# A change to a kernel

A Trainium2 kernel in raw Bass. Each change is traced through the code before it is run; then its result is given, and at the end why.

## The inputs

From the reference program:

~~~python
D_MODEL = 1024
BATCH = 1
SEQ = 256
DEPTH = 1
HEAD_DIM = 64
RMS_EPS = 1e-6
NEG_INF = -1e30
ATTN_SCALE = HEAD_DIM ** -0.5
POOL_WIDTH = 512
POOL_GROUPS = 4
POOL_GROUP_DIM = POOL_WIDTH // POOL_GROUPS
POOL_WINDOWS = (2, 4, 8, 16)
SWA_Q_HEADS = 8
SWA_KV_HEADS = 2
SWA_GROUP = SWA_Q_HEADS // SWA_KV_HEADS
SWA_WINDOW = 128
SWA_BLOCK = 128
SWA_WIDTH = SWA_Q_HEADS * HEAD_DIM
SWA_KV_WIDTH = SWA_KV_HEADS * HEAD_DIM
MOBA_HEADS = 8
MOBA_BLOCK = 256
MOBA_TOPK = 3
MOBA_Q_CHUNK = 64
MOBA_WIDTH = MOBA_HEADS * HEAD_DIM
N_BRANCH = 3
IN_SIZES = (POOL_WIDTH, POOL_WIDTH,
            SWA_WIDTH, SWA_KV_WIDTH, SWA_KV_WIDTH, SWA_WIDTH,
            MOBA_WIDTH, MOBA_WIDTH, MOBA_WIDTH, MOBA_WIDTH,
            N_BRANCH * D_MODEL)
IN_WIDTH = sum(IN_SIZES)
DEPTH_2 = 2
CHUNK = 64
LEFT_CHUNKS = 8
BAND_CHUNKS = LEFT_CHUNKS + 1
BAND = BAND_CHUNKS * CHUNK
MIX_WIDTH = D_MODEL
RWKV_WIDTH = MIX_WIDTH // 2
ATT_WIDTH = MIX_WIDTH - RWKV_WIDTH
DECAY_LORA = 64
def setup_inputs(seed=0):
    out = dict(first_inputs(seed))
    for name, value in second_inputs(seed + 1).items():
        if name != "x":
            out[name + "_2"] = value
    return out
def setup_inputs(seed=0):
    import zlib
    import numpy as np
    out = dict(_drawn_inputs(seed))
    spreads = {}
    factors = {'sink_logits': 8.0,
     'l0_a0_2': 3.565,
     'l0_k_k_2': 4.249,
     'l0_lnx_b_2': 6.618,
     'l1_pw1_b_2': 6.966,
     'l1_dw_b_2': 3.564,
     'l1_ln_b_2': 7.48,
     'l1_pw2_b_2': 4.721}
    for name, (base, spread) in spreads.items():
        noise = np.random.default_rng([zlib.crc32(name.encode()), seed]).standard_normal(out[name].shape)
        drawn = base * np.exp(spread * noise) if base else spread * noise
        out[name] = __import__('jax').numpy.asarray(drawn.astype(out[name].dtype))
    for name, factor in factors.items():
        out[name] = (out[name] * factor).astype(out[name].dtype)
    return out
~~~

## The kernel

This version passes the check below. Parts that the changes do not touch are left out, as marked.

~~~python
from contextlib import ExitStack
import math
import numpy as np
import concourse.bass as bass
from concourse import mybir
F32 = mybir.dt.float32
F32R = mybir.dt.float32r
ALU = mybir.AluOpType
ACT = mybir.ActivationFunctionType
AX_X = mybir.AxisListType.X
P = 128
T = 256
NT = T // P
DM = 1024
KC = DM // P
HD = 64
# ... lines 17 to 20 left out
C = 32
# ... lines 22 to 27 left out
UCOLS = 288
# ... lines 29 to 31 left out
Q2, K2, V2 = 1792, 2304, 2816
def shape_constants():
    names, parts, at = {}, [], 0
# ... lines 35 to 66 left out
CONST, NKEEP, CONSTS = shape_constants()
# ... lines 68 to 74 left out
for _name, _k in VECS:
    VROW[_name] = NVROWS
    NVROWS += _k
# ... lines 78 to 83 stand in the diff
        self.turn = 0
    def use(self, name, bank=None):
        if bank is None:
            bank = self.turn
            self.turn ^= 1
        assert name not in self.uses
        self.uses[name] = (bank, self.count[bank])
        self.count[bank] += 1
        return name
    def unit(self, kind, w, row, col, last):
        self.units.append((kind, w, row, col))
        self.done[len(self.units) - 1] = last
def plan():
# ... lines 97 to 100 left out
    def t_units(tag, w, col, n):
        for i in range(n):
            s.unit("T", w, 0, col + 256 * i, s.use(f"{tag}{i}"))
    def nat_units(tag, w, col, banks):
        s.unit("N", w, 0, col, None)
        for b, bank in enumerate(banks):
# ... lines 107 to 135 left out
    for m, w in enumerate(("w_proj_a", "w_proj_b", "w_proj_c")):
        t_units(f"g{m}_", "w_in", GATES + m * DM, 4)
        for i in range(2):
            s.use(f"pr{m}_{2 * i}", 6)
            s.unit("TH", w, 0, 512 * i, s.use(f"pr{m}_{2 * i + 1}", 7))
# ... lines 141 to 163 stand in the diff
        s.use(f"sae{c}", 2), s.use(f"sao{c}", 3)
        if c < NCH - 1:
            s.use(f"st{c}", 1)
# ... lines 167 to 204 left out
RW_ORDER = (6, 2, 3, 0, 1, 4, 5)
# ... lines 206 to 209 left out
def build(nc, A, consts_d, ext_d, out_d):
    PL = plan()
# ... lines 212 to 222 left out
    with ctx:
        def sb(name, shape, dt=F32):
            return ctx.enter_context(nc.sbuf_tensor(name, shape, dt))
        sems = {}
        def E(name):
            if name not in sems:
                sems[name] = ctx.enter_context(nc.semaphore(name))
            return sems[name]
# ... lines 231 to 233 left out
        with ExitStack() as y_ctx:
            yh = y_ctx.enter_context(nc.sbuf_tensor("yh", [P, 12, T], F32R))
            yl = y_ctx.enter_context(nc.sbuf_tensor("yl", [P, 12, T], F32R))
# ... lines 237 to 243 left out
        ptb = sb("ptb", [P, 2, 384])
        ytmp = sb("ytmp", [P, 2, 512])
        extra_t = sb("extra_t", [P, 2, 512])
        thb = sb("thb", [P, 2, 514])
        with ExitStack() as split_ctx:
            xh = split_ctx.enter_context(nc.sbuf_tensor("xh", [P, KC, T], F32R))
            xl = split_ctx.enter_context(nc.sbuf_tensor("xl", [P, KC, T], F32R))
        over = sb("over", [P, 2 * KC * T])
        NSLOT = 13
        arena = sb("arena", [P, NSLOT * 1024])
# ... lines 254 to 257 left out
        ident = const("ident")
        at = CONST["mask_swa"][0]
        unfold = cst[:, at:at + 4 * P]
        def slot(n, count=1):
            return arena[:, n * 1024:(n + count) * 1024]
        def oslot(n, count=1):
            return over[:, n * 1024:(n + count) * 1024]
        def chunks(ap):
            return ap.rearrange("p (c t) -> p c t", t=T)
        def tiles(ap):
            return ap.rearrange("p (s n) -> p s n", s=NT)
        def vcol(name, i=0):
            return vt[:, VROW[name] + i:VROW[name] + i + 1]
# ... lines 271 to 282 left out
        sz = [chunks(slot(2 + m)) for m in range(3)]
# ... lines 284 to 294 left out
        dwrows = arena[:, 6 * 1024 + P:6 * 1024 + 3 * P]
        absent_tap = dwrows[96:128, P + 96:2 * P]
        scratch = slot(11, 2)
        gained = slot(1, 2)
        SSG = small[:, 122:126]
        R12 = small[:, 126:128]
        gfin = slot(5)
        band = arena[:, 4096:6144].rearrange("p (h m) -> p h m", h=8)
        extr = arena[0:8, 3 * 1024:3 * 1024 + 384]
        rT, kT, vT = chunks(slot(0)), chunks(slot(1)), chunks(slot(2))
        xwa, xg = arena[:, 3072:3072 + T], arena[:, 3072 + T:3072 + 2 * T]
        q2, k2, v2 = chunks(slot(7)), chunks(slot(8)), tiles(slot(12))
        keep = slot(9)
        lora = arena[:, 10240:10240 + 1536].rearrange("p (m n) -> p m n", m=3)
        def spare(low, c):
            return yover[:, (12 * low + c) * T:(12 * low + c + 4) * T]
# ... lines 311 to 324 stand in the diff
        def S(c):
            place = extra_t if c < 4 else over[:, 2048:3072].rearrange("p (i n) -> p i n", i=2)
            return place[:, (c % 4) // 2, (c % 2) * 256:(c % 2) * 256 + 256]
        SA = tiles(slot(4))
# ... lines 329 to 336 left out
        def shifted(i):
            at = 5120 + (i % 3) * 8 * UCOLS
# ... lines 339 to 343 left out
        def bank(name):
            return banks[:, PL.uses[name][0], :]
        def wait_full(eng, name):
            b, n = PL.uses[name]
            eng.wait_ge(filled[b], n + 1)
        def wait_empty(eng, name):
            b, n = PL.uses[name]
            eng.wait_ge(emptied[b], n + 1)
        def full(name):
            return filled[PL.uses[name][0]]
        def empty(name):
            return emptied[PL.uses[name][0]]
# ... lines 356 to 360 left out
        def head_views(a):
            kind, h = divmod(a, 8)
            hp, pair = HD * (h % 2), h // 2
# ... lines 364 to 369 left out
        def combo_cols(g):
            tt, par = divmod(g, 2)
# ... lines 372 to 374 left out
        def _(sp):
# ... lines 376 to 378 left out
            for n in range(NU):
                kind, w, r, c = UNITS[n]
                rows, cols = {"TH": (512, 512), "N": (512, 512), "D": (256, 1024)}.get(kind, (1024, 256))
# ... lines 382 to 429 left out
            nc.gpsimd.tensor_copy(extr[:, 257:384], extr[:, 256:257].broadcast_to([8, 127])).then_inc(E("rel_extended"), 1)
# ... lines 431 to 483 left out
        def _(act):
            chain = [0]
            unit = [0]
            ysplit = [0]
            def mark(ins):
                chain[0] += 1
                ins.then_inc(E("act_steps"), 1)
            def sync():
                act.wait_ge(E("act_steps"), chain[0])
# ... lines 493 to 499 left out
            def next_unit():
                split(unit[0] + 2)
                unit[0] += 1
            def copy_out(dst, name, cols=512, scale=1.0):
                wait_full(act, name)
                src = bank(name)[:, 0:cols]
                if len(dst.shape) == 3:
                    src = src.rearrange("p (a b) -> p a b", a=dst.shape[1])
                nc.scalar.activation(dst, src, ACT.Copy, scale=scale).then_inc(empty(name), 1)
# ... lines 509 to 523 left out
            def split_norm(tag):
                for q in range(4):
                    wait_full(act, f"{tag}_t{q}")
                    for i in range(2):
                        k = 2 * q + i
                        nc.scalar.activation(xh[:, k, :], bank(f"{tag}_t{q}")[:, i * T:(i + 1) * T], ACT.Copy,
                                             scale=vcol(GAIN[tag], k)).then_inc(E("norm_hi"), 1)
# ... lines 531 to 535 left out
            def split_y(chunk, n, use):
                k = ysplit[0]
                ysplit[0] += 1
                wait_empty(act, use)
                nc.scalar.activation(yh[:, chunk:chunk + n, :], chunks(ytmp[:, k % 2, 0:n * T]), ACT.Copy)\
                    .then_inc(E("y_hi"), 1)
            def exps(a):
                act.wait_ge(E("neg_max"), a + 1)
                k = a % 8
                m = NMAX[:, 2 * k:2 * k + 2]
                for i, (lo, hi) in enumerate(((0, P), (P, 384))):
                    nc.scalar.activation(att[:, a % 2, lo:hi], att[:, a % 2, lo:hi], ACT.Exp, bias=m[:, i:i + 1],
                                         accum_out=DEN[:, 2 * k + i:2 * k + i + 1]).then_inc(E("exp_done"), 1)
# ... lines 549 to 556 stand in the diff
                        if a >= 2:
# ... lines 558 to 575 stand in the diff
            split(0)
            copy_out(vt[:, 0:8], "vec0", 8)
# ... lines 578 to 589 left out
            nc.scalar.activation(vt[:, 8:NVROWS], bank("vec1")[:, 256 + 8:256 + NVROWS], ACT.Copy)\
                .then_inc(empty("vec1"), 1)
# ... lines 592 to 601 left out
            nc.scalar.activation(omu, vt[:, b:b + 14], ACT.Copy, scale=-1.0, bias=1.0).then_inc(E("vec_cols_ready"), 1)
# ... lines 603 to 611 left out
            for g in range(2):
                r = slice(g * HD, (g + 1) * HD)
                nc.scalar.activation(bk[r, g, :], bank("bkv")[r, 0:T], ACT.Copy).then_inc(E("keys_out"), 1)
            nc.scalar.activation(bvt, bank("bkv")[:, T:2 * T], ACT.Copy).then_inc(empty("bkv"), 1)
# ... lines 616 to 621 left out
            def step():
                s = next(heads, None)
# ... lines 624 to 630 stand in the diff
                if i == 0:
                    copy_out(bv, "bv", 256)
# ... lines 633 to 646 left out
            for m in range(3):
                for i in range(4):
# ... lines 649 to 654 left out
                    nc.scalar.activation(gate[:, 2 * i:2 * i + 2, :], chunks(bank(name)), ACT.Tanh, scale=0.5)\
                        .then_inc(empty(name), 1)
# ... lines 657 to 659 left out
            for k in range(8):
                act.wait_ge(E("merged"), k // 2 + 1)
                nc.scalar.activation(xh[:, k, :], merged[:, k, :], ACT.Copy, scale=0.5).then_inc(E("merged_hi"), 1)
            for _ in range(3):
# ... lines 664 to 682 stand in the diff
                    wait_empty(act, f"rw{RW_ORDER[n - 2]}")
# ... lines 684 to 690 stand in the diff
                    nc.scalar.activation(xg, xg, ACT.Tanh, scale=0.5).then_inc(E("xg_tanh"), 1)
                elif n == 1:
                    for tag, dst, bias in (("z", LD, HW0), ("a", aT, HA0)):
                        for i in range(2):
                            wait_full(act, f"{tag}{i}")
                            for j in range(2):
# ... lines 697 to 699 left out
                                if j:
                                    ins.then_inc(empty(f"{tag}{i}"), 1)
# ... lines 702 to 705 left out
                elif n == 2:
# ... lines 707 to 711 left out
                    nc.scalar.activation(rk, kk, ACT.Square).then_inc(E("kk_squares"), 1)
                elif n == 3:
                    wait_full(act, "kn")
                    nc.scalar.activation(rk[:, 0:T], bank("kn")[:, 0:T], ACT.Sqrt).then_inc(empty("kn"), 1)
                elif n == 5:
                    act.wait_ge(E("prev_log"), 1)
                    nc.scalar.activation(Pc, Lc, ACT.Exp).then_inc(E("decay_exps"), 1)
# ... lines 719 to 732 stand in the diff
                        ts = tset[g % 2]
                        use = f"{name}_{g}"
                        if name == "AV":
                            wait_full(act, use)
                            tt, par = divmod(g, 2)
                            nc.scalar.activation(Z[:, 1, tt, par::2, :],
                                                 bank(use)[:, 0:256].rearrange("p (h d) -> p h d", h=4), ACT.Copy)\
# ... lines 740 to 745 stand in the diff
            def half(t):
                return slice(t * P, (t + 1) * P)
            def group_squares(t):
                wait_empty(act, f"gm{t}")
                nc.scalar.activation(ysq[:, :, half(t)], centred[:, :, half(t)], ACT.Square).then_inc(E("gn_squares"), 1)
            def group_deviation(t):
                wait_full(act, f"gv{t}")
                nc.scalar.activation(group_sd[:, half(t)], bank(f"gv{t}")[:, 0:P], ACT.Sqrt, scale=1.0 / HD, bias=EPSG)\
                    .then_inc(empty(f"gv{t}"), 1)
# ... lines 755 to 760 left out
            for t in range(NT):
                act.wait_ge(E("rwkv_out"), t + 1)
                nc.scalar.activation(yh[:, 0:4, half(t)], centred[:, :, half(t)], ACT.Copy).then_inc(E("rwkv_hi"), 1)
# ... lines 764 to 838 left out
        def _(dve):
            chain = [0]
            unit = [0]
            ysplit = [0]
            def mark(ins):
                chain[0] += 1
                ins.then_inc(E("dve_steps"), 1)
                return chain[0]
            def sync(n=None):
                dve.wait_ge(E("dve_steps"), n or chain[0])
# ... lines 849 to 856 left out
            def next_unit():
                split(unit[0] + 2)
                unit[0] += 1
# ... lines 860 to 904 left out
            def split_y(chunk, n):
                k = ysplit[0]
                ysplit[0] += 1
                dve.wait_ge(E("y_hi"), k + 1)
                nc.vector.tensor_tensor(yl[:, chunk:chunk + n, :], chunks(ytmp[:, k % 2, 0:n * T]),
                                        yh[:, chunk:chunk + n, :].bitcast(F32), ALU.subtract).then_inc(E("y_lo"), 1)
            def scores(a):
# ... lines 912 to 916 left out
                src = bank(f"sc{a}")
# ... lines 918 to 921 left out
                else:
# ... lines 923 to 925 left out
                    nc.vector.scalar_tensor_tensor(out=buf[:, P:384], in0=src[:, P:384], scalar=SCALE,
                                                   in1=b[:, T - 1::-1], op0=ALU.mult, op1=ALU.add)\
                        .then_inc(empty(f"sc{a}"), 1)
# ... lines 929 to 938 left out
            def probabilities(a):
# ... lines 940 to 942 left out
                if a < 8:
                    mark(nc.vector.tensor_tensor(den, den, ES[:, 2 * k:2 * k + 2], ALU.add))
                    sync()
                mark(nc.vector.reciprocal(den, den))
                sync()
# ... lines 948 to 971 stand in the diff
            scale_rows()
            split(0)
# ... lines 974 to 981 left out
            for i in range(2):
                wait_full(dve, f"mix{i}")
                for j in range(2):
# ... lines 985 to 988 left out
                    if j:
                        ins.then_inc(empty(f"mix{i}"), 1)
# ... lines 991 to 1015 left out
            for m in range(3):
# ... lines 1017 to 1019 left out
                for i in range(2):
                    for j in range(2):
# ... lines 1022 to 1025 left out
                        dst = merged[:, 2 * q:2 * q + 2, :] if m == 0 else chunks(thb[:, q % 2, 0:512])
# ... lines 1027 to 1077 left out
            split_norm("n2")
            norms[0] += 1
            dve.wait_ge(E("rstd_ready"), norms[0])
# ... lines 1081 to 1091 stand in the diff
                    c = 2 * u + j
                    dst = (rT, kT, vT)[c // 4][:, c % 4, :] if c < 12 else (xwa, xg)[c - 12]
                    ins = nc.vector.scalar_tensor_tensor(
                        out=dst, in0=bank(name)[:, j * T:(j + 1) * T], scalar=omu[:, c:c + 1],
                        in1=thb[:, n % 2, 257 * j:257 * j + T], op0=ALU.mult, op1=ALU.add)
                    if j:
# ... lines 1098 to 1107 stand in the diff
                elif n == 2:
                    wait_empty(dve, "z0")
                    wait_empty(dve, "z1")
                    mark(nc.vector.tensor_scalar(LD, LD, 1.0, -0.5 * DECAY, ALU.add, ALU.mult))
# ... lines 1112 to 1116 left out
                    nc.vector.tensor_tensor_scan(Lc, keep, LD, 0.0, ALU.mult, ALU.add).then_inc(E("cumulated"), 1)
                elif n == 3:
                    dve.wait_ge(E("cumulated"), 1)
                    nc.vector.tensor_tensor(Pprev, Lc, LD, ALU.subtract).then_inc(E("prev_log"), 1)
                    wait_empty(dve, "kn")
                    mark(nc.vector.tensor_scalar(rk[:, 0:T], rk[:, 0:T], 1e-12, None, ALU.max))
                    sync()
                    nc.vector.reciprocal(rk[:, 0:T], rk[:, 0:T]).then_inc(E("key_norms"), 1)
                elif n == 5:
                    for i in range(2):
                        h = slice(512 * i, 512 * i + 512)
# ... lines 1128 to 1176 stand in the diff
                return ap.rearrange("p (h t) -> p h t", h=4)
            def masked(dst, use, mask, last=True):
                m = const(mask).rearrange("p (o t) -> p o t", o=1).broadcast_to([P, 4, P])
                ins = nc.vector.tensor_tensor(four(dst), four(bank(use)), m, ALU.mult)
                if last:
# ... lines 1182 to 1189 stand in the diff
                        use = f"{name}_{g}"
                        ts = tset[g % 2]
                        wait_full(dve, use)
                        if name == "GN":
# ... lines 1194 to 1199 left out
                            nc.vector.tensor_tensor(four(ts[4]), four(ts[0]), idb, ALU.add).then_inc(E("series_begun"), 1)
# ... lines 1201 to 1204 left out
                        elif name == "D2":
                            nc.vector.tensor_copy(ts[3], bank(use)).then_inc(empty(use), 1)
                        elif name in ("X2", "X4", "X8"):
# ... lines 1208 to 1211 left out
                            nc.vector.tensor_tensor(ts[4], ts[4], bank(use), ALU.add).then_inc(empty(use), 1)
                        elif name == "ZZ":
                            tt, par = divmod(g, 2)
                            wait_empty(dve, f"Z1_{g}")
                            nc.vector.tensor_tensor(Z[:, :, tt, par::2, :].rearrange("p w h d -> p h w d"),
# ... lines 1217 to 1222 stand in the diff
            def heads_of(ap):
                return ap.rearrange("p (h d) -> p h d", d=HD)
            for c in range(NCH):
                tt, pb = c // 4, 32 * (c % 4)
# ... lines 1227 to 1233 left out
                for par in range(2):
                    use = f"sa{'eo'[par]}{c}"
                    wait_full(dve, use)
                    nc.vector.tensor_tensor(heads_of(SA[pb:pb + C, tt, :])[:, par::2, :], heads_of(bank(use)[pb:pb + C, 0:T]),
                                            Z[pb:pb + C, 1, tt, par::2, :], ALU.add).then_inc(empty(use), 1)
                upto = const("upinc32").rearrange("p (o t) -> p o t", o=1).broadcast_to([P, 2, P])
                for par in range(2):
                    use = f"pr{'eo'[par]}{c}"
                    wait_full(dve, use)
                    at = 512 * (c // 2 % 2) + T * (c % 2)
# ... lines 1244 to 1250 left out
            def half(ap, t):
# ... lines 1252 to 1383 left out
        def _(pe):
            mm = nc.tensor.matmul
            seen = [0] * 8
            unit = [0]
            def take(name):
                b, n = PL.uses[name]
                assert n == seen[b], name
                seen[b] += 1
                if n:
                    pe.wait_ge(emptied[b], n)
                return bank(name)
            def give(ins, name):
                ins.then_inc(full(name), 1)
# ... lines 1397 to 1415 left out
            def t_unit(name, source=None, halves=False):
                u = unit[0]
                arrived(u)
                h, l = w_views(u, 256)
                out = take(name)
                order = [(t, k) for t in range(2) for k in range(KC)]
                if halves:
                    order = [(t, 4 * i + k) for i in range(2) for t in range(2) for k in range(4)]
                for t, k in order:
                    if t == 0:
                        wait_chunk(source, k)
                    c = slice(t * P, (t + 1) * P)
                    ins = three(out[:, t * T:(t + 1) * T], h[:, k, c], l[:, k, c], xh[:, k, :], xl[:, k, :],
                                k == 0 and not (halves and t), (t, k) == order[-1] or (not halves and k == KC - 1))
                give(ins, name)
# ... lines 1431 to 1443 left out
            def nat_unit(names, half, ah=xh, al=xl, source=None, turn=None, part=None):
                turn = half if turn is None else turn
                u = unit[0]
                if part != 1:
                    arrived(u)
                else:
                    u -= 1
                h, l = w_views(u, 512)
                for s in range(NT) if part is None else (part,):
                    out = bank(names[s]) if turn else take(names[s])
                    for k in range(4):
                        c, rows = 4 * half + k, slice(s * P, (s + 1) * P)
                        if s == 0:
                            wait_chunk(source, c)
                        ins = three(out, ah[:, c, rows], al[:, c, rows], h[:, k, :], l[:, k, :],
                                    turn == 0 and k == 0, turn == 1 and k == 3)
                    if turn:
                        give(ins, names[s])
                if not turn and part != 0:
                    ins.then_inc(E("unit_summed"), 1)
# ... lines 1464 to 1494 left out
            def heads_step(s, base, n):
# ... lines 1496 to 1503 left out
                if s % 2 == 0 and s < n:
                    outs = [take(f"sc{first + par}") for par in range(2)]
# ... lines 1506 to 1594 left out
            for m in range(3):
# ... lines 1596 to 1602 left out
                for i in range(2):
                    th_unit((f"pr{m}_{2 * i}", f"pr{m}_{2 * i + 1}"), 4 * m)
# ... lines 1605 to 1614 stand in the diff
                for p in range(4):
                    if use == "gv":
                        pe.wait_ge(E("gn_squares"), p // 2 + 1)
                    ins = mm(out[32 * p:32 * p + 32, 0:T], head_ones[:, 48:80], src[:, p * T:(p + 1) * T],
                             start=True, stop=True)
                give(ins, use)
            def unfold_rows(use, src):
                for i in range(2):
                    out = take(f"{use}{i}")
                    for j in range(2):
# ... lines 1625 to 1650 stand in the diff
                elif n == 5:
# ... lines 1652 to 1671 stand in the diff
            pe.wait_ge(E("scaled_keys"), 3)
# ... lines 1673 to 1679 stand in the diff
                            wait_empty(pe, f"{need}_{g}")
                        if name == "X2":
                            pe.wait_ge(E("series_begun"), g + 1)
                        elif name in ("AV", "Z1") and g < 2:
                            for t2 in range(NT):
                                wait_empty(pe, f"nat_{'vn' if name == 'AV' else 'an'}{t2}")
                        out = take(f"{name}_{g}")
                        for i, (tt, h) in enumerate(combo_cols(g)):
# ... lines 1688 to 1699 left out
                            elif name == "Z1":
                                ins = mm(o.rearrange("p (w d) -> p w d", w=2), m(ts[4]), Z[:, :, tt, h, :],
                                         start=True, stop=True)
                            else:
                                lhs, rhs = {"N2": (1, 0), "D2": (0, 1), "N4": (3, 5), "X2": (3, 4), "D4": (5, 3),
# ... lines 1705 to 1710 stand in the diff
                out = take(f"wt{tt}")
                for p in range(4):
                    ins = nc.tensor.transpose(out[:, p * P:(p + 1) * P], Z[:, 0, tt, 2 * p:2 * p + 2, :].rearrange("p h d -> p (h d)"), ident)
                give(ins, f"wt{tt}")
            wait_empty(pe, "wt0"), wait_empty(pe, "wt1")
            pe.wait_ge(E("state_zeroed"), 1)
            pe.wait_ge(E("scaled_keys"), 5)
            for name in ("kn", "bn"):
                for t2 in range(NT):
                    wait_empty(pe, f"nat_{name}{t2}")
            def attention_part(c, s, ks):
# ... lines 1722 to 1726 left out
                rows = slice(s * P, (s + 1) * P)
# ... lines 1728 to 1731 left out
            def rwkv_part(c, s):
# ... lines 1733 to 1738 left out
                rows = slice(s * P, (s + 1) * P)
# ... lines 1740 to 1742 left out
            def both_parities(one, n=4):
                for p in range(n):
                    last = [one(p, par) for par in range(2)]
# ... lines 1746 to 1770 left out
            for c in range(NCH):
                tt, pb = c // 4, 32 * (c % 4)
                rows = slice(pb, pb + C)
# ... lines 1774 to 1790 left out
                outs = [take(f"sa{e}{c}") for e in "eo"]
# ... lines 1792 to 1796 left out
                outs = [take(f"pr{e}{c}") for e in "eo"]
# ... lines 1798 to 1923 left out
~~~

## The check

Each version is built for the chip and then run in the instruction-level simulator with its race detector on. The run must end, and the outputs must be finite and agree with the reference within bounds. A version can fail by a data race, a semaphore race, a deadlock, NaN or inf, wrong values, a read of memory that it has not written, or a refusal by the build. The simulator fills memory that was never written with NaN and refuses most reads of bytes that still belong to an earlier tile.

## Change 1, to the kernel above

~~~diff
--- before.py
+++ after.py
@@ -78,6 +78,7 @@
 INVERSE = [("GN", "dve"), ("GA", "dve"), ("GD", "dve"), ("AV", "act"), ("N2", "act"), ("D2", "dve"),
            ("N4", "act"), ("X2", "dve"), ("D4", "act"), ("X4", "dve"), ("D8", "act"), ("X8", "dve"),
            ("Z1", "act"), ("EZ", "act"), ("ZZ", "dve")]
+HEAD_TURNS = {3 * n + 1: n for n in range(10)}
 class Plan:
     def __init__(self):
         self.units, self.uses, self.count, self.done = [], {}, [0] * 8, {}
@@ -141,23 +142,31 @@
     heads(0, 16)
     proj_out("wo", "w_out")
     norm("n2")
+    for n, i in enumerate(RW_ORDER):
+        s.unit("T", "l0_w_in_2", 0, 256 * i, s.use(f"rw{i}"))
+        if n == 1:
+            for i in range(2):
+                s.use(f"z{i}", 2 + i), s.use(f"a{i}", 4 + i)
+            s.use("gg0", 6), s.use("gg1", 7)
+        elif n == 3:
+            s.use("kn", 6)
+        elif n == 5:
+            s.use("kn_b0", 7), s.use("kn_b1", 6)
     t_units("q2_", "l0_w_in_2", Q2, 2)
-    t_units("k2_", "l0_w_in_2", K2, 2)
+    s.use("nat_vn0", 2), s.use("nat_vn1", 3)
+    s.unit("T", "l0_w_in_2", 0, K2, s.use("k2_0"))
+    s.use("bo0", 4), s.use("bo1", 5)
+    s.unit("T", "l0_w_in_2", 0, K2 + 256, s.use("k2_1"))
+    s.use("nat_kn0", 2), s.use("nat_kn1", 3)
     nat_units("v2_", "l0_w_in_2", V2, (6, 7))
-    for i in RW_ORDER:
-        s.unit("T", "l0_w_in_2", 0, 256 * i, s.use(f"rw{i}"))
+    s.use("nat_bn0", 2), s.use("nat_bn1", 3)
+    s.use("nat_an0", 0), s.use("nat_an1", 1)
     heads(16, 8)
-    for name in ("z", "a", "gg"):
-        s.use(f"{name}0", 6), s.use(f"{name}1", 7)
-    s.use("kn", 6), s.use("kn_b0", 7), s.use("kn_b1", 6)
-    s.use("bo0", 7), s.use("bo1", 6)
-    for name in ("an", "vn", "kn", "bn"):
-        s.use(f"nat_{name}0"), s.use(f"nat_{name}1")
-    rot = 2
+    rot = 0
     for pair in range(2):
         for name, _ in INVERSE:
             for g in (2 * pair, 2 * pair + 1):
-                s.use(f"{name}_{g}", rot % 8)
+                s.use(f"{name}_{g}", (0, 1, 6, 7)[rot % 4])
                 rot += 1
     s.use("wt0"), s.use("wt1")
     for c in range(NCH):
@@ -311,14 +320,13 @@
         LD, aT, gT = (ap.rearrange("p c t -> p (c t)") for ap in (ytmp[:, :, :], extra_t[:, :, :], chunks(slot(6))))
         kk, rk, Lc, Pprev = spare(1, 8), spare(0, 8), spare(1, 0), spare(0, 0)
         Pc, Pinv, bonus = slot(9), LD, oslot(3)
-        aTil, bTil, kTil, rTil = oslot(2), slot(5), slot(1), slot(0)
-        bHat, kHat = slot(7), slot(4)
+        aTil, bTil, kTil, rTil = Pprev, kk, slot(1), slot(0)
+        bHat, kHat = rk, Lc
         Bn, Kn, Vn = tiles(slot(3)), tiles(slot(10)), tiles(slot(11))
         Z = oslot(0, 2).rearrange("p (w s h d) -> p w s h d", w=2, s=NT, h=8)
         An = Z[:, 0, :, :, :].rearrange("p s h d -> p s (h d)")
-        tset = [[slot(n)[:, 512 * (i % 2):512 * (i % 2) + 512] for i, n in enumerate(ns)]
-                for ns in ((2, 2, 4, 4, 7, 7), (9, 9, 12, 12, 12, 12))]
-        tset[1][4], tset[1][5] = extra_t[:, 0, :], extra_t[:, 1, :]
+        tset = [[half for pair in places for half in (pair[:, 0:512], pair[:, 512:1024])]
+                for places in ((slot(2), kHat, bHat), (slot(9), oslot(2), extra_t.rearrange("p i n -> p (i n)")))]
         WT = chunks(slot(2))
         def products(g):
             return slot((7, 9, 8, 12)[g])
@@ -549,8 +557,8 @@
                 if a < 8:
                     nc.scalar.activation(ES[:, 2 * k:2 * k + 2], m, ACT.Exp, bias=sinkb[:, a:a + 1])\
                         .then_inc(E("exp_done"), 1)
-            def heads_step(s, base, n, with_unit=True):
-                pair = (base + s) // 2
+            def heads_step(s, n):
+                pair = s // 2
                 if s % 2 == 0 and s:
                     for a in (2 * pair - 2, 2 * pair - 1):
                         wait_full(act, f"pt{a}")
@@ -558,18 +566,23 @@
                             wait_full(act, f"o{a // 2 - 1}")
                         nc.scalar.activation(ptb[:, a % 2, :], bank(f"pt{a}")[:, 0:384], ACT.Copy).then_inc(empty(f"pt{a}"), 1)
                 if s % 2 and s < n:
-                    exps(base + s)
-                if with_unit:
-                    next_unit()
+                    exps(s)
+                next_unit()
                 if s % 2 == 0 and s < n:
-                    exps(base + s)
+                    exps(s)
                 if s % 2 and s > 1:
-                    if base == 0:
-                        split_y(3 + pair, 1, f"o{pair - 1}")
-                    else:
-                        wait_full(act, f"o{pair - 1}")
-                        nc.scalar.activation(yh[:, 3 + pair - base // 2, :], bank(f"o{pair - 1}")[:, 0:T], ACT.Copy)\
-                            .then_inc(E("o_hi"), 1)
+                    split_y(3 + pair, 1, f"o{pair - 1}")
+            def heads_moved(s, base, n):
+                pair = (base + s) // 2
+                if s % 2 == 0 and s:
+                    for a in (2 * pair - 2, 2 * pair - 1):
+                        wait_full(act, f"pt{a}")
+                        wait_full(act, f"o{a // 2 - 1}")
+                        nc.scalar.activation(ptb[:, a % 2, :], bank(f"pt{a}")[:, 0:384], ACT.Copy).then_inc(empty(f"pt{a}"), 1)
+                elif s > 1:
+                    wait_full(act, f"o{pair - 1}")
+                    nc.scalar.activation(yh[:, 3 + pair - base // 2, :], bank(f"o{pair - 1}")[:, 0:T], ACT.Copy)\
+                        .then_inc(E("o_hi"), 1)
             act.dma_start(vrows[0:8, :], vec("norm_g").rearrange("(k c) -> k c", c=P)).then_inc(E("norm_g_loaded"), 16)
             act.wait_ge(E("x_loaded"), 32)
             squares()
@@ -624,7 +637,7 @@
                 if s is None:
                     next_unit()
                 else:
-                    heads_step(s, 0, 16)
+                    heads_step(s, 16)
             next_unit()
             for i in range(2):
                 silu_tanh(f"bz{i}", 2 + i)
@@ -664,19 +677,9 @@
                 next_unit()
             squares("wo", gain=True)
             split_norm("n2")
-            for i in range(2):
+            act.wait_ge(E("shift_zeroed"), 4)
+            for n, u in enumerate(RW_ORDER):
                 next_unit()
-                copy_out(q2[:, 2 * i:2 * i + 2, :], f"q2_{i}")
-            for i in range(2):
-                next_unit()
-                copy_out(k2[:, 2 * i:2 * i + 2, :], f"k2_{i}")
-            next_unit()
-            next_unit()
-            copy_out(v2[:, 0, :], "v2_0")
-            copy_out(v2[:, 1, :], "v2_1")
-            act.wait_ge(E("shift_zeroed"), 4)
-            next_unit()
-            for n, u in enumerate(RW_ORDER):
                 name = f"rw{u}"
                 wait_full(act, name)
                 if n >= 2:
@@ -684,7 +687,6 @@
                 for j in range(2):
                     nc.scalar.activation(thb[:, n % 2, 257 * j + 1:257 * j + 257], bank(name)[:, j * T:(j + 1) * T],
                                          ACT.Copy, scale=vcol("l0_shift_mu_2", 2 * u + j)).then_inc(E("mu_part"), 1)
-                heads_step(n, 16, 8, with_unit=n < 6)
                 if n == 0:
                     wait_empty(act, "rw6")
                     nc.scalar.activation(xwa[0:64, :], xwa[0:64, :], ACT.Tanh).then_inc(E("xw_tanh"), 1)
@@ -719,14 +721,26 @@
                     nc.scalar.activation(Pinv, Lc, ACT.Exp, scale=-1.0).then_inc(E("decay_exps"), 1)
                     nc.scalar.activation(Pprev, Pprev, ACT.Exp).then_inc(E("decay_exps"), 1)
                     nc.scalar.activation(pcs[:, :], Lc[:, C - 1::C], ACT.Exp).then_inc(E("decay_exps"), 1)
-            for n in range(7, 10):
-                heads_step(n, 16, 8, with_unit=False)
-            for name, dst in (("an", An), ("vn", Vn), ("kn", Kn), ("bn", Bn)):
+            def transposed_out(name, dst):
                 copy_out(dst[:, 0, :], f"nat_{name}0")
                 copy_out(dst[:, 1, :], f"nat_{name}1")
+            for i in range(2):
+                next_unit()
+                copy_out(q2[:, 2 * i:2 * i + 2, :], f"q2_{i}")
+            transposed_out("vn", Vn)
+            for i in range(2):
+                next_unit()
+                copy_out(k2[:, 2 * i:2 * i + 2, :], f"k2_{i}")
+            next_unit()
+            transposed_out("kn", Kn)
+            next_unit()
+            copy_out(v2[:, 0, :], "v2_0")
+            copy_out(v2[:, 1, :], "v2_1")
+            transposed_out("bn", Bn)
+            transposed_out("an", An)
             next_unit()
             for pair in range(2):
-                for name, who in INVERSE:
+                for i, (name, who) in enumerate(INVERSE):
                     for g in (2 * pair, 2 * pair + 1):
                         if who != "act":
                             continue
@@ -740,6 +754,11 @@
                                 .then_inc(empty(use), 1)
                         else:
                             copy_out(ts[{"N2": 5, "N4": 0, "D4": 1, "D8": 5, "Z1": 0, "EZ": 1}[name]], use)
+                    turn = len(INVERSE) * pair + i
+                    if turn in HEAD_TURNS:
+                        heads_moved(HEAD_TURNS[turn], 16, 8)
+                    if turn - 1 in HEAD_TURNS and HEAD_TURNS[turn - 1] < 8:
+                        exps(16 + HEAD_TURNS[turn - 1])
             for i in range(2):
                 copy_out(WT[:, :, i * P:(i + 1) * P], f"wt{i}")
             next_unit()
@@ -948,24 +967,26 @@
                 for i, (lo, hi) in enumerate(((0, P), (P, 384))):
                     nc.vector.tensor_scalar(att[:, a % 2, lo:hi], att[:, a % 2, lo:hi], den[:, i:i + 1], None, ALU.mult)\
                         .then_inc(E("probs_ready"), 1)
+            def heads_out(s, base):
+                pair = (base + s) // 2 - 1
+                if base == 0:
+                    k = ysplit[0]
+                    wait_full(dve, f"o{pair}")
+                    nc.vector.scalar_tensor_tensor(out=ytmp[:, k % 2, 0:T], in0=bank(f"o{pair}")[:, 0:T], scalar=0.5,
+                                                   in1=sz[1 + pair // 4][:, pair % 4, :], op0=ALU.mult, op1=ALU.mult)\
+                        .then_inc(empty(f"o{pair}"), 1)
+                    split_y(4 + pair, 1)
+                else:
+                    c = 4 + pair - base // 2
+                    dve.wait_ge(E("o_hi"), pair - base // 2 + 1)
+                    nc.vector.tensor_tensor(yl[:, c, :], bank(f"o{pair}")[:, 0:T], yh[:, c, :].bitcast(F32),
+                                            ALU.subtract).then_inc(empty(f"o{pair}"), 1)
             def heads_step(s, base, n):
                 if s % 2 == 0:
                     if s < n:
                         scores(base + s), scores(base + s + 1)
                 elif s > 1:
-                    pair = (base + s) // 2 - 1
-                    if base == 0:
-                        k = ysplit[0]
-                        wait_full(dve, f"o{pair}")
-                        nc.vector.scalar_tensor_tensor(out=ytmp[:, k % 2, 0:T], in0=bank(f"o{pair}")[:, 0:T], scalar=0.5,
-                                                       in1=sz[1 + pair // 4][:, pair % 4, :], op0=ALU.mult, op1=ALU.mult)\
-                            .then_inc(empty(f"o{pair}"), 1)
-                        split_y(4 + pair, 1)
-                    else:
-                        c = 4 + pair - base // 2
-                        dve.wait_ge(E("o_hi"), pair - base // 2 + 1)
-                        nc.vector.tensor_tensor(yl[:, c, :], bank(f"o{pair}")[:, 0:T], yh[:, c, :].bitcast(F32),
-                                                ALU.subtract).then_inc(empty(f"o{pair}"), 1)
+                    heads_out(s, base)
             def heads_after(s, base, n):
                 if s < n:
                     probabilities(base + s)
@@ -1081,11 +1102,8 @@
             for s in range(NT):
                 mark(nc.vector.tensor_scalar(xn[:, s, :], gained[:, s * DM:(s + 1) * DM], RSTD[:, s:s + 1], None, ALU.mult))
             sync()
-            for i in range(6):
+            for n, u in enumerate(RW_ORDER):
                 next_unit()
-            dve.wait_ge(E("band_ready"), 1)
-            next_unit()
-            for n, u in enumerate(RW_ORDER):
                 dve.wait_ge(E("mu_part"), 2 * n + 2)
                 name = f"rw{u}"
                 for j in range(2):
@@ -1098,10 +1116,6 @@
                         ins.then_inc(empty(name), 1)
                     else:
                         mark(ins)
-                heads_step(n, 16, 8)
-                if n < 6:
-                    next_unit()
-                heads_after(n, 16, 8)
                 if n == 0:
                     dve.wait_ge(E("xg_tanh"), 1)
                     nc.vector.tensor_scalar(xg, xg, 1.0, 0.5, ALU.add, ALU.mult).then_inc(E("xg_ready"), 1)
@@ -1128,49 +1142,49 @@
                         wait_full(dve, f"kn_b{i}")
                         nc.vector.tensor_tensor(kk[:, h], kk[:, h], bank(f"kn_b{i}"), ALU.mult)\
                             .then_inc(empty(f"kn_b{i}"), 1)
-            wait_full(dve, "rw5")
-            for n in range(7, 10):
-                heads_step(n, 16, 8)
-                if n == 7:
-                    for c in range(4):
-                        mark(nc.vector.tensor_scalar(chunks(rk)[:, c, :], chunks(aT)[:, c, :], 1.0, vcol("l0_k_a_2", c),
-                                                     ALU.subtract, ALU.mult))
-                    sync()
-                    mark(nc.vector.scalar_tensor_tensor(out=slot(1), in0=rk, scalar=1.0, in1=slot(1), op0=ALU.add,
-                                                        op1=ALU.mult))
-                heads_after(n, 16, 8)
-                if n == 7:
-                    sync()
-                    mark(nc.vector.tensor_tensor(rk, slot(0), slot(1), ALU.mult))
-                    dve.wait_ge(E("decay_exps"), 4)
-                    wait_empty(dve, "kn_b0")
-                    wait_empty(dve, "kn_b1")
-                    nc.vector.scalar_tensor_tensor(out=aTil, in0=kk, scalar=-1.0, in1=Pprev, op0=ALU.mult, op1=ALU.mult)\
-                        .then_inc(E("scaled_keys"), 1)
-                elif n == 8:
-                    sync()
-                    for c in range(4):
-                        nc.vector.tensor_scalar(chunks(rk)[:, c, :], chunks(rk)[:, c, :], vcol("l0_r_k_2", c), None,
-                                                ALU.mult).then_inc(E("bonus_terms"), 1)
-                    mark(nc.vector.tensor_tensor(aT, aT, kk, ALU.mult))
-                    mark(nc.vector.tensor_tensor(slot(1), slot(1), Pinv, ALU.mult))
-            sync()
-            wait_full(dve, "sc23")
-            wait_empty(dve, "sc22")
-            wait_empty(dve, "sc23")
             def by_chunk(ap):
                 return ap.rearrange("p (c t) -> p c t", t=C)
             pcb = pcs[:, :].rearrange("p (c o) -> p c o", o=1).broadcast_to([P, 32, C])
+            next_unit()
+            wait_full(dve, "kn_b1")
+            for c in range(4):
+                mark(nc.vector.tensor_scalar(chunks(rk)[:, c, :], chunks(aT)[:, c, :], 1.0, vcol("l0_k_a_2", c),
+                                             ALU.subtract, ALU.mult))
+            sync()
+            mark(nc.vector.scalar_tensor_tensor(out=slot(1), in0=rk, scalar=1.0, in1=slot(1), op0=ALU.add, op1=ALU.mult))
+            sync()
+            mark(nc.vector.tensor_tensor(rk, slot(0), slot(1), ALU.mult))
+            next_unit()
+            dve.wait_ge(E("decay_exps"), 4)
+            wait_empty(dve, "kn_b0")
+            wait_empty(dve, "kn_b1")
+            nc.vector.scalar_tensor_tensor(out=aTil, in0=kk, scalar=-1.0, in1=Pprev, op0=ALU.mult, op1=ALU.mult)\
+                .then_inc(E("scaled_keys"), 1)
+            sync()
+            for c in range(4):
+                nc.vector.tensor_scalar(chunks(rk)[:, c, :], chunks(rk)[:, c, :], vcol("l0_r_k_2", c), None,
+                                        ALU.mult).then_inc(E("bonus_terms"), 1)
+            next_unit()
+            mark(nc.vector.tensor_tensor(aT, aT, kk, ALU.mult))
+            mark(nc.vector.tensor_tensor(kTil, kTil, Pinv, ALU.mult))
+            next_unit()
+            sync()
             nc.vector.tensor_tensor(by_chunk(kHat), by_chunk(kTil), pcb, ALU.mult).then_inc(E("scaled_keys"), 1)
+            dve.wait_ge(E("scaled_keys"), 1)
             nc.vector.tensor_tensor(bTil, aT, Pinv, ALU.mult).then_inc(E("scaled_keys"), 1)
+            next_unit()
             dve.wait_ge(E("scaled_keys"), 3)
+            wait_full(dve, "bo1")
             nc.vector.tensor_tensor(by_chunk(bHat), by_chunk(bTil), pcb, ALU.mult).then_inc(E("scaled_keys"), 1)
             nc.vector.tensor_tensor(rTil, rTil, Pc, ALU.mult).then_inc(E("scaled_keys"), 1)
+            next_unit()
+            wait_full(dve, "v2_1")
             for i in range(2):
                 wait_full(dve, f"bo{i}")
                 nc.vector.tensor_tensor(bonus[:, 512 * i:512 * i + 512], bank(f"bo{i}"), slot(2)[:, 512 * i:512 * i + 512],
                                         ALU.mult).then_inc(empty(f"bo{i}"), 1)
             next_unit()
+            dve.wait_ge(E("band_ready"), 1)
             wait_empty(dve, "bo1")
             wait_full(dve, "nat_bn1")
             def four(ap):
@@ -1182,8 +1196,21 @@
                     ins.then_inc(empty(use), 1)
                 else:
                     mark(ins)
+            def heads_between(turn):
+                if turn in HEAD_TURNS:
+                    n = HEAD_TURNS[turn]
+                    if n % 2 == 0 and n < 8:
+                        scores(16 + n)
+                    elif n % 2 and n > 1:
+                        heads_out(n, 16)
+                elif turn - 1 in HEAD_TURNS:
+                    n = HEAD_TURNS[turn - 1]
+                    if n % 2 == 0 and n < 8:
+                        scores(17 + n)
+                elif turn - 2 in HEAD_TURNS:
+                    heads_after(HEAD_TURNS[turn - 2], 16, 8)
             for pair in range(2):
-                for name, who in INVERSE:
+                for i, (name, who) in enumerate(INVERSE):
                     for g in (2 * pair, 2 * pair + 1):
                         if who != "dve":
                             continue
@@ -1217,6 +1244,7 @@
                                                     bank(use).rearrange("p (h w d) -> p h w d", h=4, w=2),
                                                     ts[0].rearrange("p (h w d) -> p h w d", h=4, w=2), ALU.add)\
                                 .then_inc(empty(use), 1)
+                    heads_between(len(INVERSE) * pair + i)
             nc.vector.memset(S(0), 0.0).then_inc(E("state_zeroed"), 1)
             dve.wait_ge(E("state_zeroed"), 1)
             decayed = thb[:, 0, 0:T]
@@ -1605,10 +1633,6 @@
                     step()
             proj_out("wo", xh, xl, "merged")
             norm_transposes("n2")
-            for name in ("q2_0", "q2_1", "k2_0", "k2_1"):
-                t_unit(name, "n2" if name == "q2_0" else None)
-            for half in range(2):
-                nat_unit(("v2_0", "v2_1"), half)
             head_ones = const("head_ones")
             def head_rows(use, src):
                 out = take(use)
@@ -1625,26 +1649,32 @@
                         p = 2 * i + j
                         ins = mm(out[:, j * T:(j + 1) * T], unfold[:, p * P:(p + 1) * P], src[:, 0:T], start=True, stop=True)
                     give(ins, f"{use}{i}")
+            def transposes(name, src):
+                for tt in range(NT):
+                    out = take(f"nat_{name}{tt}")
+                    for p in range(4):
+                        ins = nc.tensor.transpose(out[:, p * P:(p + 1) * P], src[:, p * T + tt * P:p * T + tt * P + P], ident)
+                    give(ins, f"nat_{name}{tt}")
             for n, u in enumerate(RW_ORDER):
-                t_unit(f"rw{u}")
-                if n == 0:
-                    for name in ("q2_0", "q2_1", "k2_0", "k2_1", "v2_0", "v2_1"):
-                        wait_empty(pe, name)
-                heads_step(n, 16, 8)
+                t_unit(f"rw{u}", None if n else "n2")
                 if n == 1:
                     pe.wait_ge(E("lora_loaded"), 48)
                     pe.wait_ge(E("xw_tanh"), 1)
-                    for tag, rows, m, x in (("z", slice(0, 64), 0, xwa), ("a", slice(64, 128), 1, xwa),
-                                            ("gg", slice(0, 128), 2, xg)):
-                        if tag == "gg":
-                            pe.wait_ge(E("xg_ready"), 1)
-                        for i in range(2):
-                            out = take(f"{tag}{i}")
-                            for j in range(2):
-                                c = 2 * i + j
-                                ins = mm(out[:, j * T:(j + 1) * T], lora[rows, m, c * P:(c + 1) * P], x[rows, :],
-                                         start=True, stop=True)
-                            give(ins, f"{tag}{i}")
+                    for i in range(2):
+                        outs = [take(f"z{i}"), take(f"a{i}")]
+                        for j in range(2):
+                            c = 2 * i + j
+                            last = [mm(out[:, j * T:(j + 1) * T], lora[rows, m, c * P:(c + 1) * P], xwa[rows, :],
+                                       start=True, stop=True)
+                                    for out, rows, m in ((outs[0], slice(0, 64), 0), (outs[1], slice(64, 128), 1))]
+                        give(last[0], f"z{i}"), give(last[1], f"a{i}")
+                    pe.wait_ge(E("xg_ready"), 1)
+                    for i in range(2):
+                        out = take(f"gg{i}")
+                        for j in range(2):
+                            c = 2 * i + j
+                            ins = mm(out[:, j * T:(j + 1) * T], lora[:, 2, c * P:(c + 1) * P], xg, start=True, stop=True)
+                        give(ins, f"gg{i}")
                 elif n == 3:
                     pe.wait_ge(E("kk_squares"), 1)
                     head_rows("kn", rk)
@@ -1652,20 +1682,22 @@
                     pe.wait_ge(E("unfold_loaded"), 16)
                     pe.wait_ge(E("key_norms"), 1)
                     unfold_rows("kn_b", rk)
-            for n in range(7, 10):
-                heads_step(n, 16, 8)
-                if n == 9:
-                    pe.wait_ge(E("bonus_terms"), 4)
-                    for i in range(2):
-                        give(mm(take(f"bo{i}"), head_ones, rk[:, 512 * i:512 * i + 512], start=True, stop=True), f"bo{i}")
-            for name, src, n in (("an", aTil, 1), ("vn", slot(2), 0), ("kn", kHat, 2), ("bn", bHat, 4)):
-                if n:
-                    pe.wait_ge(E("scaled_keys"), n)
-                for tt in range(NT):
-                    out = take(f"nat_{name}{tt}")
-                    for p in range(4):
-                        ins = nc.tensor.transpose(out[:, p * P:(p + 1) * P], src[:, p * T + tt * P:p * T + tt * P + P], ident)
-                    give(ins, f"nat_{name}{tt}")
+            t_unit("q2_0")
+            t_unit("q2_1")
+            wait_empty(pe, "rw4"), wait_empty(pe, "rw5")
+            transposes("vn", slot(2))
+            t_unit("k2_0")
+            pe.wait_ge(E("bonus_terms"), 4)
+            for i in range(2):
+                give(mm(take(f"bo{i}"), head_ones, rk[:, 512 * i:512 * i + 512], start=True, stop=True), f"bo{i}")
+            t_unit("k2_1")
+            nat_unit(("v2_0", "v2_1"), 0)
+            pe.wait_ge(E("scaled_keys"), 2)
+            transposes("kn", kHat)
+            nat_unit(("v2_0", "v2_1"), 1)
+            pe.wait_ge(E("scaled_keys"), 4)
+            transposes("bn", bHat)
+            transposes("an", aTil)
             def htile(ap, tt, h):
                 hp = HD * (h % 2)
                 return ap[hp:hp + HD, (h // 2) * T + tt * P:(h // 2) * T + tt * P + P]
@@ -1673,7 +1705,7 @@
             needs = {"AV": ("GA",), "N2": ("GD", "GN"), "D2": ("AV",), "N4": ("N2", "D2"), "X2": (), "D4": ("N4",),
                      "X4": ("D4", "X2"), "D8": (), "X8": ("D8", "X4"), "Z1": ("X8", "AV"), "EZ": ("Z1",), "ZZ": ("EZ",)}
             for pair in range(2):
-                for name, _ in INVERSE:
+                for at, (name, _) in enumerate(INVERSE):
                     for g in (2 * pair, 2 * pair + 1):
                         ts = tset[g % 2]
                         for need in needs.get(name, ()):
@@ -1705,6 +1737,12 @@
                                             "X4": (1, 4), "D8": (0, 1), "X8": (5, 4), "EZ": (2, 0), "ZZ": (4, 1)}[name]
                                 ins = mm(o, m(ts[lhs]), m(ts[rhs]), start=True, stop=True)
                         give(ins, f"{name}_{g}")
+                    turn = len(INVERSE) * pair + at
+                    if turn in HEAD_TURNS:
+                        if HEAD_TURNS[turn] == 0:
+                            for use in ("q2_0", "q2_1", "k2_0", "k2_1", "v2_0", "v2_1"):
+                                wait_empty(pe, use)
+                        heads_step(HEAD_TURNS[turn], 16, 8)
             for g in range(4):
                 wait_empty(pe, f"ZZ_{g}")
             for tt in range(NT):
~~~

### Trace

1. Hunks in order.
- `HEAD_TURNS` maps turns 1,4,...,28 to head steps 0..9.
- `plan()` puts the seven rw units ahead of q2/k2/v2. It moves z to banks 2,3, a to 4,5, bo to 4,5, nat vn/kn/bn to 2,3 and an to 0,1; gg stays on 6,7. The inverse rotates over banks 0,1,6,7.
- Aliases: aTil=Pprev, bTil=kk, bHat=rk, kHat=Lc; `tset` is rebuilt from slots 2 and 9, kHat, bHat, oslot(2) and extra_t.
- ACT: `heads_moved` is added, the copies are reordered, and exps is called a turn later.
- DVE: `heads_out` is split off, the wait on `band_ready` moves, the head steps around the scaled keys go, the waits on rw5, sc22 and sc23 go, and `heads_between` is added.
- PE: rw comes first, z and a are paired, transposes become a function, and heads run inside the inverse.

2. Do bank orders in the plan match PE's `assert n == seen[b]`? Bank 6 in the plan: gg0, kn, kn_b1, v2_0. PE takes gg0 at n=1, kn at n=3, kn_b1 at n=5, then v2_0. Bank 7: gg1, kn_b0, v2_1, the same. Bank 2: z0, nat_vn0, nat_kn0, nat_bn0. Bank 4: a0, bo0. PE takes vn, k2_0, bo, k2_1, v2, kn, bn, an. Banks 0/1 receive the alternating units and then an. These orders agree. The banks of heads are left out; pr uses 6,7 and t-units use 0,1 while heads 0..15 interleave, so 2..5 fits.

3. Do the split counts match? The old ACT made 4+2+1+6=13 calls before the one ahead of the inverse; the new one makes 7+2+2+1+1=13. The old DVE made 6+1+6=13; the new one makes 7 in the rw loop and 6 among the scaled keys, 13. The plan has 7+2+2+2=13 units. They agree.

4. Can a DVE split wait on PE while PE waits on DVE? Taking the strict case, where each call needs its own unit finished: PE waits for `bonus_terms` 4 after k2_0, and DVE emits it before its third call, which needs only k2_0. The fourth needs k2_1, reachable once the bonus terms exist. `scaled_keys` 2 and 3 precede the fifth call (v2 half 0). The sixth needs v2 half 1, behind PE's wait for 2, already met. No cycle there. In the rw loop, z needs `xw_tanh` from ACT n=0, kn needs `kk_squares` from ACT n=2, and kn_b needs `key_norms` from DVE n=3. Each producer is earlier.

5. What is overwritten by aTil in Pprev? DVE waits `decay_exps` 4, the last exp, so Pprev, Pinv, Pc and pcs are complete. Input and output are the same elements. kHat over Lc comes after the same wait, and Lc's DVE reader released `prev_log`, on which ACT waited. Lc is free.

6. bTil goes over kk. Its readers are aTil and `mark(...aT, aT, kk...)`. The latter is covered by `sync()`, the former by `wait_ge(scaled_keys, 1)`. Both kHat and aTil increment that semaphore, but from one strict FIFO engine, aTil first, so value 1 means aTil. bHat over rk waits `wait_full bo1`, after PE read rk. The first rk overwrite waits `kn_b1` full, after the unfold matmuls. These close.

7. Scaled-key numbering is aTil 1, kHat 2, bTil 3, bHat 4, rTil 5. PE waits 2 for kn, 4 for bn, 3 before the grams and 5 before the chunks. The an transpose follows the wait for 4. Correct.

8. Do moved heads hit the new homes? aTil lies in yh chunks 0-3, kHat in yl 0-3, bHat in yh 8-11, bTil in yl 8-11. ACT writes `yh[:, 3 + pair - base // 2]`: s=3 gives pair 9 and chunk 4; s=9 gives pair 12 and chunk 7. DVE's `c = 4 + pair - base // 2` gives 4..7. They are disjoint. q2, k2 and v2 are slots 7, 8 and 12, which `tset` no longer names. Band is slots 4,5; bTil and kHat have left them, and bHat has left slot 7, which accounts for the removed sc waits.

9. tset[0] overwrites slot 2, kHat and bHat. DVE waits bo1 empty (bonus has read slot 2) and nat_bn1 full (PE is past vn, kn and bn) before GN. tset[1] overwrites slot 9 (Pc, read by rTil), oslot(2) (vacated) and extra_t (aT, read by bTil). PE reads rTil only after its own waits. No live reader remains.

10. Head turns. n=0: PE writes sc16/17 at turn 1, DVE runs scores(16) at 1 and scores(17) at 2; ACT exps(16) at 2; DVE probabilities(16) at 3. n=1: exps(17) at 5, probabilities(17) at 6. n=2, turn 7: PE needs both probabilities, ready by 6; ACT copies pt16, pt17 after o7. n=3, turn 10: o8 needs ptb from turn 7. Last, turn 28: PE makes o11, ACT waits for it, DVE runs `heads_out(9)`. Turn 30 does not exist, but step 9 has no probabilities. No circle.

11. Is vn read too early? PE waits rw4 and rw5 empty. Those are on the j=1 writes, and the j=0 writes come earlier on DVE; the Trainium skill calls its queue strict FIFO. c=8..11 are covered. Vn goes to slot 11 and Kn to slot 10, after PE used lora at n=1. Bn goes to slot 3 after gg read xg.

12. `dve.wait_ge(E("band_ready"), 1)` formerly stood before the rw loop. Now the loop's first trip, u=6, writes xwa and xg at arena 3072..3583, and `extr` is partitions 0..7 of 3072..3455. Can that write meet a read of extr on the way to band? The DVE write also waits `mu_part` 2, behind ACT's `shift_zeroed` 4. Who raises that, and whether it follows the extr transfer, is in left-out lines, as is the way band is built. The printed lines do not settle it; no race is established. Reads of band itself remain behind the moved wait.

13. Are z and a, issued in alternating row tiles, allowed? Rows 0-63 go to bank 2 or 3, rows 64-127 to 4 or 5. The Trainium skill's PSUM page warns about different row tiles in one bank; these are different banks. `extra_t.rearrange` is contiguous. Legal.

14. Everything traceable closes. The riskiest new access is the early xwa write against extr (step 12), closed if `shift_zeroed` carries that order; the riskiest visible one, bHat over rk, is closed by `wait_full(dve, "bo1")`. The forecast is a pass, with a data race in slot 3 as the main alternative.

Verdict before the run: it passes the check (chance of passing: 62 in 100).

### Result

The version failed with a data race.

~~~text
RaceCondition: Single-core race (core 0)
WRITE(arena) without proper synchronization with prior op READ(arena) that updates rel_stored to 16, but this WRITE only waited on rel_stored >= 0. The prior op is SDMA packets on SWDGE queue 0 (qPoolDynamic) engines 0,1,2,3,4,5,6,7 (#32 on engine 0).
Prior Instruction I-368 :  PL DMACopy wait:S[rel_extended]>=1 out=[dt.float32@rel_bias_extended_set:[[384, 8], [1, 384]]] in=[dt.float32@arena_set+3072:[[13312, 8], [1, 384]]] queue=qPoolDynamic mode=Copy oob_is_err=True cce_op=AluOpType.bypass single_packet=False ant_dge_precooked=False  update:S[rel_stored]+=16
Current Instruction I-2263 : DVE TensorScalarPtr wait:S[mu_part]>=2 out=[dt.float32@arena_set+3072:[[13312, 128], [1, 256]]] in=[dt.float32@banks_set:[[4096, 128], [1, 256]], dt.float32@small_set+114:[[128, 128], [1, 1]], dt.float32@thb_set:[[1028, 128], [1, 256]]] op0=AluOpType.mult reverse0=False op1=AluOpType.add reverse1=False apply_transpose=False is_tensor_scalar_addr=False is_scalar_tensor_tensor=True is_tensor_tensor_scan=False negate_second_output=False  update:S[dve_steps]++1
~~~

## Trying a fix

Step 12 left this open. I-368 reads `extr` (eight rows of 384 from 3072) and raises `rel_stored` to 16; I-2263 writes `xwa` there after `mu_part` 2 alone. Moving `band_ready` exposed it. A repair can order that store before the first such write; `rel_stored` 16 does so directly.

~~~diff
--- before.py
+++ after.py
@@ -1106,4 +1106,6 @@
                 next_unit()
                 dve.wait_ge(E("mu_part"), 2 * n + 2)
+                if n == 0:
+                    dve.wait_ge(E("rel_stored"), 16)
                 name = f"rw{u}"
                 for j in range(2):
~~~

The count of 16 means that the whole store has read `extr`, so both `xwa` and `xg` may be written, and ACT rewrites them only after DVE. Reads of `band` keep their later wait. The wait follows the first `next_unit()`, which limits the deadlock risk, though what the store itself waits for is partly left out. Other hazards formerly covered by the early `band_ready`, or in the moved heads, may still show. Chance of passing: 66 in 100.

The patched version passed the check.

The pass confirms that waiting for `rel_stored` 16 removes the reported race and that the new wait does not deadlock. The patched version was not run on a chip. The patch cures the fault and keeps the moved `band_ready`. "after `mu_part` 2 alone" is false of the program: it names the write's own wait, but DVE's earlier waits, such as the one on `rstd_ready`, stand before it in the queue.

## Why change 1 failed

A DVE write over a DMA's source needs that DMA's completion, by the message; the Trainium skill's DMA page adds that only the full 16 means done. Before the change the early `band_ready` wait most likely protected these lines; the lines that build `band` from the stored table are left out, so this is inferred from the moved wait and from the patch that passed. On a chip nothing printed orders the pair, so harm is possible: a late read would send `xwa` values into the bias table. A long gap probably hides it; not run.

The trace in hindsight. Step 12 went wrong in its weighing. It found the write, the bytes and the moved wait, then ended "The printed lines do not settle it; no race is established", and step 14 forecast a pass. The remaining waits there, on `mu_part`, the split and `shift_zeroed` through ACT, concern projections and the zeroed shift column by name. Step 12 let `shift_zeroed` stand as a possible carrier of the DMA's completion with no line for it. The moved wait was the only printed one on DVE tied to the bias path by name, and that should have tipped the forecast to a failure by data race.

Step 2 infers the banks of heads, whose lines are left out, from the printed banks of pr and the t-units.

To carry over. When a phase is moved ahead of a wait, list every buffer its writes alias and check whether that wait was what covered another access to one of them; a semaphore named for other work is not cover until a line shows it.
